# FFN hidden-state path: which block pairs go through the Strassen-style product, where their staged splits live, and the order of products, weight preparation and evacuation in the main loop

A Trainium2 kernel in Tile, reviewed for correctness before it was run.

## The reference

~~~python
import math
import jax, jax.numpy as jnp
from jax import lax
import numpy as np
D_MODEL = 1024
BATCH = 1
SEQ = 1024
DEPTH = 1
N_HEADS_A = 4
HEAD_QK = 64
HEAD_V = 2 * HEAD_QK
ATTN_WIDTH = N_HEADS_A * HEAD_V
Q_BLOCK = 128
CONV_WIDTH = 512
CONV_KERNEL = 31
Q_COLS = N_HEADS_A * 2 * HEAD_QK
K_COLS = N_HEADS_A * 2 * HEAD_QK
V_COLS = ATTN_WIDTH
GLU_COLS = 2 * CONV_WIDTH
GATE_COLS = 2 * D_MODEL
IN_COLS = Q_COLS + K_COLS + V_COLS + GLU_COLS + GATE_COLS
D_FF = ((8 * D_MODEL + 3 * 256 - 1) // (3 * 256)) * 256
N_BUCKETS = 32
MAX_EXACT = 16
MAX_DISTANCE = 128
EPS = 1e-6
NEG_INF = -1e30
kernel_name = 'hybrid_diffattn_conformer_adaln_block'
def rmsnorm(x, g):
    xf = x.astype(jnp.float32)
    y = xf * lax.rsqrt(jnp.mean(xf * xf, axis=-1, keepdims=True) + EPS)
    return y.astype(x.dtype) * g
def layernorm(x, g, b):
    xf = x.astype(jnp.float32)
    mu = jnp.mean(xf, axis=-1, keepdims=True)
    var = jnp.mean(jnp.square(xf - mu), axis=-1, keepdims=True)
    y = (xf - mu) * lax.rsqrt(var + EPS)
    return y.astype(x.dtype) * g + b
def t5_bucket(dist):
    n = jnp.maximum(dist, 0)
    large = MAX_EXACT + (jnp.log(jnp.maximum(n, 1).astype(jnp.float32) / MAX_EXACT)
                         / math.log(MAX_DISTANCE / MAX_EXACT)
                         * (N_BUCKETS - MAX_EXACT)).astype(jnp.int32)
    large = jnp.minimum(large, N_BUCKETS - 1)
    return jnp.where(n < MAX_EXACT, n, large)
def diff_attention(q, k, v, lam, rel_bias):
    b, s = q.shape[0], q.shape[1]
    nb = s // Q_BLOCK
    scale = HEAD_QK ** -0.5
    q1 = jnp.transpose(q[:, :, :, 0], (0, 2, 1, 3))
    q2 = jnp.transpose(q[:, :, :, 1], (0, 2, 1, 3))
    k1 = jnp.transpose(k[:, :, :, 0], (0, 2, 1, 3))
    k2 = jnp.transpose(k[:, :, :, 1], (0, 2, 1, 3))
    vh = jnp.transpose(v, (0, 2, 1, 3))
    q1b = jnp.moveaxis(q1.reshape(b, N_HEADS_A, nb, Q_BLOCK, HEAD_QK), 2, 0)
    q2b = jnp.moveaxis(q2.reshape(b, N_HEADS_A, nb, Q_BLOCK, HEAD_QK), 2, 0)
    starts = jnp.arange(nb, dtype=jnp.int32) * Q_BLOCK
    k_pos = jnp.arange(s, dtype=jnp.int32)
    def block(args):
        qa, qb, s0 = args
        q_pos = s0 + jnp.arange(Q_BLOCK, dtype=jnp.int32)
        dist = q_pos[:, None] - k_pos[None, :]
        bias = jnp.transpose(rel_bias[t5_bucket(dist)], (2, 0, 1)).astype(jnp.float32)
        causal = (dist >= 0)[None, None]
        s1 = jnp.einsum('bhqd,bhkd->bhqk', qa, k1).astype(jnp.float32) * scale + bias[None]
        s2 = jnp.einsum('bhqd,bhkd->bhqk', qb, k2).astype(jnp.float32) * scale + bias[None]
        p1 = jax.nn.softmax(jnp.where(causal, s1, NEG_INF), axis=-1)
        p2 = jax.nn.softmax(jnp.where(causal, s2, NEG_INF), axis=-1)
        w = (p1 - lam.astype(jnp.float32) * p2).astype(vh.dtype)
        return jnp.einsum('bhqk,bhkv->bhqv', w, vh)
    out = lax.map(block, (q1b, q2b, starts))
    out = jnp.moveaxis(out, 0, 2).reshape(b, N_HEADS_A, s, HEAD_V)
    return jnp.transpose(out, (0, 2, 1, 3))
def causal_depthwise_conv(u, w, bias):
    out = lax.conv_general_dilated(
        u, w[:, None, :], window_strides=(1,), padding=[(CONV_KERNEL - 1, 0)],
        dimension_numbers=('NWC', 'WIO', 'NWC'), feature_group_count=u.shape[-1])
    return out + bias
def setup_inputs(seed: int = 0) -> dict:
    key = jax.random.key(seed)
    ks = jax.random.split(key, 24)
    f = jnp.float32
    nrm = lambda k, shape, s: jax.random.normal(k, shape, f) * s
    L, D = DEPTH, D_MODEL
    return {
        'x': nrm(ks[0], (BATCH, SEQ, D), 1.0),
        'c': nrm(ks[1], (BATCH, D), 1.0),
        'w_ada': nrm(ks[2], (L, D, 6 * D), D ** -0.5),
        'b_ada': nrm(ks[3], (L, 6 * D), 0.02),
        'norm1_g': 1.0 + nrm(ks[4], (L, D), 0.02),
        'norm2_g': 1.0 + nrm(ks[5], (L, D), 0.02),
        'final_g': 1.0 + nrm(ks[6], (D,), 0.02),
        'w_in': nrm(ks[7], (L, D, IN_COLS), D ** -0.5),
        'lambda_q1': nrm(ks[8], (L, HEAD_QK), 0.1),
        'lambda_k1': nrm(ks[9], (L, HEAD_QK), 0.1),
        'lambda_q2': nrm(ks[10], (L, HEAD_QK), 0.1),
        'lambda_k2': nrm(ks[11], (L, HEAD_QK), 0.1),
        'rel_bias': nrm(ks[12], (N_BUCKETS, N_HEADS_A), 0.5),
        'attn_sub_g': 1.0 + nrm(ks[13], (L, HEAD_V), 0.02),
        'w_o_attn': nrm(ks[14], (L, ATTN_WIDTH, D), ATTN_WIDTH ** -0.5),
        'conv_w': nrm(ks[15], (L, CONV_KERNEL, CONV_WIDTH), CONV_KERNEL ** -0.5),
        'conv_b': nrm(ks[16], (L, CONV_WIDTH), 0.02),
        'conv_ln_g': 1.0 + nrm(ks[17], (L, CONV_WIDTH), 0.02),
        'conv_ln_b': nrm(ks[18], (L, CONV_WIDTH), 0.02),
        'w_o_conv': nrm(ks[19], (L, CONV_WIDTH, D), CONV_WIDTH ** -0.5),
        'b_o_conv': nrm(ks[20], (L, D), 0.02),
        'w_out': nrm(ks[21], (L, D, D), D ** -0.5),
        'w_ffn_in': nrm(ks[22], (L, D, 2 * D_FF), D ** -0.5),
        'w_ffn_out': nrm(ks[23], (L, D_FF, D), D_FF ** -0.5),
    }
def reference(x, c, w_ada, b_ada, norm1_g, norm2_g, final_g, w_in,
              lambda_q1, lambda_k1, lambda_q2, lambda_k2, rel_bias, attn_sub_g,
              w_o_attn, conv_w, conv_b, conv_ln_g, conv_ln_b, w_o_conv, b_o_conv,
              w_out, w_ffn_in, w_ffn_out):
    b, s, _ = x.shape
    c_act = jax.nn.silu(c)
    for l in range(DEPTH):
        ada = c_act @ w_ada[l] + b_ada[l]
        sh1, sc1, gt1, sh2, sc2, gt2 = [a[:, None, :] for a in jnp.split(ada, 6, axis=-1)]
        h = rmsnorm(x, norm1_g[l]) * (1.0 + sc1) + sh1
        proj = h @ w_in[l]
        q, k, v, glu, gates = jnp.split(
            proj, np.cumsum([Q_COLS, K_COLS, V_COLS, GLU_COLS]).tolist(), axis=-1)
        g_attn, g_conv = jnp.split(gates, 2, axis=-1)
        lam_init = 0.8 - 0.6 * math.exp(-0.3 * l)
        lam = (jnp.exp(jnp.sum(lambda_q1[l] * lambda_k1[l]))
               - jnp.exp(jnp.sum(lambda_q2[l] * lambda_k2[l])) + lam_init)
        q = q.reshape(b, s, N_HEADS_A, 2, HEAD_QK)
        k = k.reshape(b, s, N_HEADS_A, 2, HEAD_QK)
        v = v.reshape(b, s, N_HEADS_A, HEAD_V)
        a = diff_attention(q, k, v, lam, rel_bias)
        a = rmsnorm(a, attn_sub_g[l]) * (1.0 - lam_init)
        a = a.reshape(b, s, ATTN_WIDTH) @ w_o_attn[l]
        u_lin, u_gate = jnp.split(glu, 2, axis=-1)
        u = u_lin * jax.nn.sigmoid(u_gate)
        u = causal_depthwise_conv(u, conv_w[l], conv_b[l])
        u = jax.nn.silu(layernorm(u, conv_ln_g[l], conv_ln_b[l]))
        cv = u @ w_o_conv[l] + b_o_conv[l]
        y = jax.nn.sigmoid(g_attn) * a + jax.nn.sigmoid(g_conv) * cv
        x = x + gt1 * (y @ w_out[l])
        h2 = rmsnorm(x, norm2_g[l]) * (1.0 + sc2) + sh2
        fg, fu = jnp.split(h2 @ w_ffn_in[l], 2, axis=-1)
        x = x + gt2 * ((jax.nn.silu(fg) * fu) @ w_ffn_out[l])
    return rmsnorm(x, final_g)
_first_inputs = setup_inputs
def setup_inputs(seed=0):
    import zlib
    import numpy as np
    out = dict(_first_inputs(seed))
    spreads = {}
    factors = {'norm1_g': 8.0,
     'norm2_g': 4.084,
     'final_g': 2.721,
     'lambda_q1': 4.178,
     'lambda_k1': 8.0,
     'lambda_q2': 8.0,
     'attn_sub_g': 8.0,
     'conv_b': 8.0,
     'conv_ln_g': 8.0,
     'conv_ln_b': 8.0,
     'b_o_conv': 8.0}
    for name, (base, spread) in spreads.items():
        noise = np.random.default_rng([zlib.crc32(name.encode()), seed]).standard_normal(out[name].shape)
        drawn = base * np.exp(spread * noise) if base else spread * noise
        out[name] = __import__('jax').numpy.asarray(drawn.astype(out[name].dtype))
    for name, factor in factors.items():
        out[name] = (out[name] * factor).astype(out[name].dtype)
    return out
_narrow_inputs = setup_inputs
def setup_inputs(seed=0):
    out = dict(_narrow_inputs(seed))
    wider = {'final_g': 3.01,
     'lambda_q2': 12.0,
     'lambda_k2': 4.11,
     'attn_sub_g': 3.17,
     'conv_ln_g': 3.83,
     'conv_ln_b': 3.9}
    for name, times in wider.items():
        mean = out[name].mean()
        out[name] = (mean + times * (out[name] - mean)).astype(out[name].dtype)
    return out
_drawn_inputs = setup_inputs
def setup_inputs(seed=0):
    import zlib
    import numpy as np
    out = dict(_drawn_inputs(seed))
    spreads = {}
    factors = {}
    for name, (base, spread) in spreads.items():
        noise = np.random.default_rng([zlib.crc32(name.encode()), seed]).standard_normal(out[name].shape)
        drawn = base * np.exp(spread * noise) if base else spread * noise
        out[name] = __import__('jax').numpy.asarray(drawn.astype(out[name].dtype))
    for name, factor in factors.items():
        out[name] = (out[name] * factor).astype(out[name].dtype)
    return out
~~~

## The kernel before

This version passed the check below.

Parts that the change does not touch are left out, as marked.

~~~python
import math
from contextlib import ExitStack
from functools import partial
import concourse.bass as bass
import concourse.tile as tile
from concourse import mybir
from concourse.masks import make_identity
from concourse._compat import with_exitstack
F32 = mybir.dt.float32
F32R = mybir.dt.float32r
AF = mybir.ActivationFunctionType
ALU = mybir.AluOpType
AX = mybir.AxisListType
P = 128
S = 1024
D = 1024
KD = D // P
KH = KD // 2
H = 4
DQ = 64
CONV = 31
NCV = 4
DFF = 2816
NFF = DFF // P
EPS = 1e-6
LAM_INIT = 0.8 - 0.6 * math.exp(0.0)
N_BUCKETS = 32
HB = 512
NSLOT = 32
NXS = 7
E2A = 500
NAD = 3
NWV = 2
NXB = 9
WQ = (2, 2)
XA = 2
# ... lines 37 to 41 left out
KS = (5, 6)
QS = (0, 0, 2, 3, 3, 6, 7, 8)
EP = 2
NL = 2
AS = 1
W2 = 6
QL = 1
NCA = 1
NGA = 1
PLAN = [
    "W1 F9 S7,0 S7,1 F5 S6,0 W0 C5 S6,1 N6 N7 F5 S5,0 F4 S5,1 T3,0 T3,1 S4,0 F1 F2 S4,1 T3,2 T3,3 F4 N5 F2 C2 V3 N4 T2,0 S3 F1 T2,1 T2,2 F2 S2 N3 F6 N2 V2 T1,0 F1 Y1,0 T1,1 S1 S0 Y1,1 N0 F4 N1 Y1,2 V1 Y1,3 F5 C4 F1 T0,0 C5 F4 V0 Y0,0 F6 Y0,1 F6 Y0,2 Y0,3 C5 G0 G1",
    "W1 F9 S7,0 S7,1 W0 F5 F2 S6,0 S6,1 F5 N7 S5,0 C1 C1 N6 C3 S5,1 F5 T3,0 T3,1 F2 S4,0 T3,2 S4,1 T3,3 C1 F4 F1 C3 V3 F1 N4 N5 F2 T2,0 S2 T2,1 S3 T2,2 N3 F2 F2 C1 V2 F4 N2 T1,0 S1 T1,1 F1 Y1,0 N1 Y1,1 S0 Y1,2 F4 V1 N0 Y1,3 F5 T0,0 F2 C4 V0 F6 Y0,0 Y0,1 F6 Y0,2 C1 C1 G0 Y0,3 C3 G1",
    "W1 W0 F2 F9 S7,0 S7,1 F5 C1 S6,0 S6,1 N7 F6 N6 C2 S5,0 C2 S5,1 F4 F2 T3,0 T3,1 S4,0 S4,1 F1 T3,2 N5 T3,3 F4 N4 V3 T2,0 C1 F2 S3 T2,1 F2 S2 T2,2 C2 F2 N2 N3 V2 F5 T1,0 S1 T1,1 Y1,0 S0 F1 Y1,1 F1 N1 Y1,2 F3 V1 Y1,3 F5 C1 C4 N0 T0,0 F4 V0 Y0,0 F5 Y0,1 C5 Y0,2 F6 Y0,3 C2 C4 G0 G1 C2",
    "C1 F7 W0 S7,0 S7,1 F6 S6,0 F1 W1 S6,1 N6 F7 N7 S5,0 F3 C4 S5,1 F5 T3,0 T3,1 S4,0 T3,2 S4,1 N5 T3,3 N4 F3 V3 C2 F5 T2,0 T2,1 S3 S2 F1 T2,2 N3 N2 F2 V2 F3 F2 T1,0 S1 Y1,0 T1,1 S0 Y1,1 Y1,2 Y1,3 N0 C2 V1 N1 T0,0 F3 V0 C9 F3 Y0,0 F1 Y0,1 F6 F5 Y0,2 G0 G1 Y0,3",
]
WL = (2, 5, 9)
ORD = "100"
CG = (2, 4)
CO = (1, 2)
OAD = 2
AG = (0, 0, 0, 1, 0, 0, 1, 0, 1, 0, 0, 0, 2, 1, 0, 1)
WS = 2
OCH = False
WA = (0, 0, 0, 0, 4, 4, 5, 5, 7)
AO = (0, 0, 1, 0, 0, 0, 2, 0)
AW = ((1, 0, 0, 1, 0, 7, 3, 0), (0, 0, 0, 0, 0, 0, 0, 0))
NWB = 10
LEAD = 6
LEAD2 = 4
NST = 9
GP = 3
GB = ("A11", "S1", "S2", "S4", "S3", "A12", "A22")
CN = ((4, 0), (5, 0), (5, 1), (6, 0), (7, 0))
A_MAX = 2.0 ** 64 * (1.0 - 2.0 ** -24)
SQ_MAX = 2.0 ** 118 * (1.0 - 2.0 ** -20)
O_BADA = 0
O_N1G = 48
O_N2G = 56
O_FG = 64
O_CB = 72
O_LNG = 76
O_LNB = 80
O_BOC = 84
O_SUBG = 92
O_CW = 93
N_VEC = O_CW + NCV * CONV
@with_exitstack
def tile_hybrid_block(ctx: ExitStack, tc: tile.TileContext, xT, vecs, cvec, lamv, relb, bsel, bmask, jrev,
                      w_ada, w_v, w_in, w_oa, w_oc, w_out, w_fi, w_fo, outT):
    nc = tc.nc
    class Chain:
        def __init__(self):
            self.last = None
        def __call__(self, f, *args, **kw):
            if self.last is None:
                self.last = f(*args, **kw)
            else:
# ... lines 99 to 101 left out
    class Engine:
        def __init__(self, engine):
            self.engine, self.chain, self.last = engine, None, None
        def __getattr__(self, name):
            return partial(self.run, getattr(self.engine, name))
        def run(self, f, *args, **kw):
            self.last = self.chain(f, *args, **kw) if self.chain else f(*args, **kw)
            return self.last
    V, A, T, G = Engine(nc.vector), Engine(nc.scalar), Engine(nc.tensor), nc.gpsimd
    def in_order(on, engines):
        for e in engines:
            e.chain = Chain() if on else None
    const = ctx.enter_context(tc.tile_pool(name="const", bufs=1))
    wp = ctx.enter_context(tc.tile_pool(name="wp", bufs=2))
    tp = ctx.enter_context(tc.tile_pool(name="tp", bufs=4))
    sp = ctx.enter_context(tc.tile_pool(name="sp", bufs=NSLOT))
    dp = ctx.enter_context(tc.tile_pool(name="dp", bufs=1, space=bass.MemoryType.DRAM))
    def slot(name, dt=F32):
        return sp.tile([P, S], dt, tag="s4", name=name)
    def t2(name, dt=F32):
        return tp.tile([P, HB], dt, tag="t2", name=name)
# ... lines 123 to 127 left out
    def hf_sl(hf):
        return slice(hf * HB, (hf + 1) * HB)
    def split_hi(dst, src, scale=1.0):
        return A.activation(dst, src, AF.Copy, scale=scale)
    def split(hi, lo, src):
        split_hi(hi, src)
        V.tensor_tensor(out=lo, in0=src, in1=hi.bitcast(F32), op=ALU.subtract)
    def modulate(hi, lo, tmp, x, rstd, scale, shift):
        V.scalar_tensor_tensor(out=tmp, in0=x, scalar=scale, in1=rstd, op0=ALU.mult, op1=ALU.mult)
        A.activation(hi, tmp, AF.Identity, bias=shift)
        V.scalar_tensor_tensor(out=lo, in0=tmp, scalar=shift, in1=hi.bitcast(F32), op0=ALU.add, op1=ALU.subtract)
    class Weights:
        def __init__(self, src, n, name):
            self.src, self.n, self.name = src, n, name
        def load(self):
            self.raw = wp.tile([P, D], F32, tag="wraw", name=f"wr_{self.name}")
            if len(self.src.shape) == 3:
                k = self.src.shape[0]
                nc.sync.dma_start(self.raw[:, :self.n].rearrange("p (a n) -> p a n", a=k),
                                  self.src.rearrange("a p n -> p a n"))
            else:
                nc.sync.dma_start(self.raw[:, :self.n], self.src)
        def high(self):
            self.hi = wp.tile([P, D], F32R, tag="whi", name=f"wh_{self.name}")
            split_hi(self.hi[:, :self.n], self.raw[:, :self.n])
        def low(self):
            self.lo = wp.tile([P, D], F32R, tag="wlo", name=f"wl_{self.name}")
            V.tensor_tensor(out=self.lo[:, :self.n], in0=self.raw[:, :self.n], in1=self.hi.bitcast(F32)[:, :self.n],
                            op=ALU.subtract)
        def all(self):
            self.load()
            self.high()
            self.low()
            return self.hi, self.lo
    def load_w(src, n, name):
# ... lines 163 to 167 left out
    def gemm_cols(ps, w, acts, cs):
        n = len(acts)
        for k, (ah, al) in enumerate(acts):
            ks = slice(k * P, (k + 1) * P)
# ... lines 172 to 174 left out
    def sum_squares(st, m, src, n=KD, dve=False, one=False):
        sq = t2("sq")[:, 0:st.shape[-1]]
        if dve:
            last = V.tensor_tensor(out=sq, in0=src, in1=src, op=ALU.mult)
# ... lines 179 to 182 left out
        elif m < n - 1 or one:
            V.tensor_tensor(out=sum_squares.acc, in0=sum_squares.acc, in1=sq, op=ALU.add)
        if one and m == n - 1:
            T.matmul(st, ones, sum_squares.acc, start=True, stop=True)
        elif m >= n - 2 and not one:
            T.matmul(st, ones, sq if m == n - 1 else sum_squares.acc, start=(m == n - 2), stop=(m == n - 1))
        return last
    def rstd_from(pss, scale, after=None, new=None):
        if after is not None:
            table("natural_log", after)
        rs = []
        for ps in pss:
            r = (new or t2)("rstd")[:, 0:ps.shape[-1]]
            rs.append(r)
            lns = A.activation(r, ps, AF.Ln, bias=eps, scale=scale)
# ... lines 198 to 201 left out
    def col(g, k):
        return cols[:, g * KD + k:g * KD + k + 1]
    def ada_sum(g, k, ch, run=lambda f, *a, **kw: f(*a, **kw)):
        i = g * KD + k
        run(V.tensor_tensor_reduce, out=ch, in0=ch, in1=crow, scale=1.0, scalar=bada[:, i:i + 1], op0=ALU.mult,
# ... lines 207 to 212 left out
    def ada_fetch(pool, tag, bufs=1):
        if len(ada_todo) > KD:
            ch = pool.tile([P, D], F32, tag=tag, name="ada1", bufs=bufs)
            nc.sync.dma_start(ch, w_ada[ada_todo[0]])
            ada_in.append((ada_todo.pop(0), ch, (tag, bufs)))
    def ada_step(pool, n=1, fixed=False):
        for _ in range(n):
# ... lines 220 to 228 left out
    def conv_steps(p, n):
# ... lines 230 to 234 left out
        for a in range(S - n, -1, -n):
            src = u[p]
            acc = conv_pool[0].tile([P, n], F32, tag=f"cacc{n}", name="cacc", bufs=1)
# ... lines 238 to 260 left out
    GA = 2 * H + 2 * NCV
    vec = const.tile([P, N_VEC], F32, name="vec")
    nc.sync.dma_start(vec, vecs)
    ident = const.tile([P, P], F32, name="ident")
    ones = const.tile([P, P], F32, name="ones")
    G.memset(ones, 1.0)
    make_identity(nc, ident)
    small = const.tile([P, 16], F32, name="small")
# ... lines 269 to 273 left out
    crow = const.tile([P, D], F32, name="crow")
    nc.sync.dma_start(crow[0:1, :], cvec)
    bada = const.tile([P, 6 * KD], F32, name="bada")
# ... lines 277 to 280 left out
    pad = const.tile([P, 16], F32, name="pad")
    G.memset(pad, 0.0)
    cols = const.tile([P, 6 * KD], F32, name="cols")
# ... lines 284 to 290 left out
    psG = ctx.enter_context(tc.tile_pool(name="psG", bufs=2, space=bass.MemoryType.PSUM))
    def bankG(name):
        return psG.tile([P, HB], F32, tag="G", name=name)
    with tc.tile_pool(name="psS", bufs=2, space=bass.MemoryType.PSUM) as psS, \
            tc.tile_pool(name="psT", bufs=2, space=bass.MemoryType.PSUM) as psT:
        def bankT(name):
            return psT.tile([P, HB], F32, tag="T", name=name)
# ... lines 298 to 335 left out
        with tc.tile_pool(name="st", bufs=2) as st:
            def xtile(k, hf):
                t = st.tile([P, HB], F32, tag="xs", name=f"xs{k}", bufs=NXB)
                nc.sync.dma_start(t, xT[k][:, hf_sl(hf)])
                return t
            def ada_load(k):
                adas.append([])
                for g in range(2):
                    ch = st.tile([P, D], F32, tag="ada", name="adac", bufs=NAD)
                    nc.sync.dma_start(ch, w_ada[g, k])
                    adas[k].append(ch)
            def wv_load(k):
                wr = st.tile([P, D], F32, tag="wvr", name="wvr", bufs=NWV)
# ... lines 349 to 359 left out
            def wqk_load():
                for j in range(2):
                    raw = wp.tile([P, D], F32, tag="wraw", name="wqk")
                    nc.sync.dma_start(raw, w_in[j * H])
                    wqr.append(raw)
            def wqk_split(j):
                hi = wp.tile([P, D], F32R, tag="whi", name="wqkh")
                lo = wp.tile([P, D], F32R, tag="wlo", name="wqkl")
# ... lines 368 to 407 left out
            vps = [psS.tile([P, S], F32, tag="S", name="vacc") for _ in range(2)]
# ... lines 409 to 466 left out
            vps = [psS.tile([P, S], F32, tag="S", name="vacc") for _ in range(2)]
# ... lines 468 to 480 left out
        wt = ax.enter_context(tc.tile_pool(name="wt", bufs=8))
        Bw = wt.tile([P, H, 2 * P], F32, name="Bw", tag="Bw", bufs=1)
# ... lines 483 to 502 left out
        brow = dp.tile([H, 384], F32, name="brow")
# ... lines 504 to 515 left out
        class Proj:
            def __init__(self, col, begin, evac):
                self.begin, self.evac = begin, evac
                self.w = Weights(w_in[col], D, f"in{col}")
            def step(self, s):
                hf, k = divmod(s, KD)
                if s == 0:
# ... lines 523 to 549 left out
        def gate_proj(p):
            def begin():
                gts[p] = wt.tile([P, S], F32, tag="gt", name=f"gt{p}", bufs=1)
# ... lines 553 to 579 left out
        class Softmax:
            def __init__(self, h, i, qk):
                self.h, self.i, self.qk, self.n = h, i, qk, (i + 1) * P
                st = tp.tile([P, 16], F32, tag="mn", name="mn", bufs=4)
# ... lines 584 to 601 left out
            def run(self, j):
                mn, w0 = self.mn, self.w0
                if self.n > HB:
                    ps = psS.tile([P, S], F32, tag="S", name="sc")
                    self.scores(j, ps)
                    V.tensor_reduce(out=mn[:, 2 + j:3 + j], in_=ps[:, 0:w0], axis=AX.X, op=ALU.min)
                    e = wt.tile([P, S], F32, tag="e", name="e", bufs=4)
                    self.softmax(j, ps, e)
                    self.es.append(e)
                elif j == 0:
                    pt = psS.tile([P, S], F32, tag="S", name="sc")
                    et = wt.tile([P, S], F32, tag="e", name="e", bufs=4)
# ... lines 614 to 633 left out
        def turn(jp, t, ws):
# ... lines 635 to 645 left out
            th, tl = (wt.tile([P, n], F32R, tag=f"wt{n}", name=nm, bufs=2 if last else 6) for nm in ("wth", "wtl"))
# ... lines 647 to 745 left out
    with tc.tile_pool(name="ps2", bufs=6, space=bass.MemoryType.PSUM) as ps2, ExitStack() as fxs:
        sxs = ExitStack()
        sx = sxs.enter_context(tc.tile_pool(name="sx", bufs=NXS))
        def xslot(name, dt=F32):
            return sx.tile([P, S], dt, tag="x4", name=name)
        def bank(name):
            return ps2.tile([P, HB], F32, tag="B", name=name)
        conv_pool[0] = sx
        convs.extend(conv_steps(p, S) for p in range(NCA, NCV))
        class ConvNorm:
            def means(self):
                advance(convs, S)
                self.mus = []
                acc = sx.tile([P, S], F32, tag=f"cacc{S}", name="csum", bufs=1)
# ... lines 760 to 802 left out
        stages = dict(zip(CN, (cn.means, cn.center, squares, cn.scales, cn.finish)))
        def ga(m, w, low):
            y.append(xslot(f"y{m}"))
            for hf in range(2):
# ... lines 807 to 810 left out
                if hf == 0:
                    low()
                    if m == NGA:
                        split_a(range(AS, H))
        def oa(m0, w, low):
            for i, m in enumerate((m0, m0 + 1)):
                for hf in range(2):
# ... lines 818 to 821 left out
                    if i == 0 and hf == 1:
                        low()
        def gc(m, w, low):
            sgcs.append(slot(f"sgc{m}"))
            for hf in range(2):
# ... lines 827 to 867 left out
        h2acts = []
        def oc(m0, w, low):
            for i, m in enumerate((m0, m0 + 1)):
                yh = slot(f"yh{m}", F32R)
# ... lines 872 to 914 left out
        x1_d = dp.tile([KD, P, S], F32, name="x1_d")
        g_d = dp.tile([NFF, P, S], F32, name="g_d")
        gs_d = dp.tile([NST * 7, P, S], F32R, name="gs_d")
        acts = {}
        fx, ada_last = [], []
        def fslot(name, dt=F32):
            return fx[0].tile([P, S], dt, tag="raw", name=name, bufs=2)
        def act_block(name, j, src):
            t = slot(f"{name}_{j}", F32R)
            acts.setdefault(name, []).append(t)
            split(t[:, :HB], t[:, HB:], src)
        def apply0(m):
            norms[0].apply(m)
            act_block("A11" if m < KH else "A12", m % KH, x1[m][:, :HB])
        def wo(i, w, low):
            hf, m = divmod(i, KD)
            hs = hf_sl(hf)
            if i == 0:
                ada_step(None, len(ada_in), OCH)
                sxs.close()
                fx.append(fxs.enter_context(tc.tile_pool(name="fx", bufs=1)))
                for _ in range(2):
                    ada_fetch(fx[0], "raw", 2)
            if hf == 0:
                x1.append(slot(f"x1_{m}"))
                nc.sync.dma_start(x1[m], xT[m])
            low()
            ps = bank("wo")
            gemm_half(ps, w, yacts, hf)
            if i == KD + WS:
                norms[0].stat()
            V.scalar_tensor_tensor(out=x1[m][:, hs], in0=ps, scalar=col(2, m), in1=x1[m][:, hs],
                                   op0=ALU.mult, op1=ALU.add)
            G.dma_start(x1_d[m][:, hs], x1[m][:, hs])
            norms[hf].add(m)
            ada_step(fx[0], AW[hf][m], OCH)
            if hf:
                for j in range(WA[m], WA[m + 1]):
                    apply0(j)
            if i == 2 * KD - 2:
                pairs[0].load()
                pairs[1].load()
                for n in range(LEAD):
                    prepare(n)
        class Pair:
            PRODUCTS = (("A11", "B11", "X"), ("S1", "T1", "Z"), ("S2", "T2", "X"), ("S4", "B22", "Z"),
                        ("S3", "T3", "X"), ("A12", "B21", "Y"), ("A22", "T4", "X"))
            n = HB
            def __init__(self, i):
                self.i = i
                self.up = i % 2 == 1
                self.f = i // 2 * 2
                self.w, self.banks, self.kept = {}, {}, {}
            def shape(self, ap):
                return ap
            def raw(self, odd):
                if odd:
                    return fx[0].tile([P, D], F32, tag="raw", name="rawu", bufs=2)
                return wp.tile([P, D], F32, tag="wraw", name="rawg")
            def load(self):
                raw = []
                for n in range(2):
                    raw.append(self.raw(self.up))
                    nc.sync.dma_start(raw[n], w_fi[self.f + n + (NFF if self.up else 0)])
                (b11, b21), (b12, b22) = ((t[:, :HB], t[:, HB:]) for t in raw)
                self.b = dict(B11=b11, B21=b21, B12=b12, B22=b22)
            def source(self, name):
                b, n = self.b, self.n
                if name == "T1":
                    self.t = fx[0].tile([P, S], F32, tag="tt", name="tt", bufs=2)
                if name[0] == "T":
                    b[name] = self.shape(self.t[:, n:2 * n] if name == "T3" else self.t[:, :n])
                    x, y = dict(T1=("B12", "B11"), T2=("B22", "T1"), T3=("B22", "B12"), T4=("B21", "T2"))[name]
                    V.tensor_tensor(out=b[name], in0=b[x], in1=b[y], op=ALU.subtract)
                return b[name]
            def prepare(self, p):
                self.low(self.high(p))
            def high(self, p):
                name = self.PRODUCTS[p][1]
                src = self.b[name] if name in self.b else self.source(name)
                w = self.w[name] = weight_block()
                split_hi(self.shape(w[:, :self.n]), src)
                return w, src
            def low(self, part):
                w, src = part
                n = self.n
                V.tensor_tensor(out=self.shape(w[:, n:2 * n]), in0=src, in1=self.shape(w[:, :n].bitcast(F32)),
                                op=ALU.subtract)
            def blocks(self, name):
                return acts[name]
            def product(self, p, part=None):
                an, bn, x = self.PRODUCTS[p]
                part = part or range(self.n // P)
                if part[0] == 0:
                    self.first = x not in self.banks
                first = self.first
                if first and part[0] == 0:
                    self.banks[x] = bank("f" + x.lower())
                w = self.w[bn]
                for k in part:
                    a = self.blocks(an)[k]
                    ks = slice(k * P, (k + 1) * P)
                    ls = slice(self.n + k * P, self.n + (k + 1) * P)
                    mm3(self.banks[x], w[:, ks], w[:, ls], a[:, :HB], a[:, HB:], first and k == 0,
                        k == self.n // P - 1, skip_group_check=not first)
            def keep(self, name, x):
                self.kept[name] = t2("kept" + name)
                A.activation(self.kept[name], self.banks[x], AF.Copy)
            def out(self, hf, n, x, kept=None):
                sg = hidden[self.f + n] = hidden.get(self.f + n) or slot(f"g{self.f + n}")
                sg, ps = sg[:, hf_sl(hf)], self.banks[x]
                if not self.up:
                    if kept:
                        V.tensor_tensor(out=sg, in0=ps, in1=self.kept[kept], op=ALU.add)
# ... lines 1029 to 1033 left out
                    ps = t
                V.tensor_tensor(out=sg, in0=ps, in1=sg, op=ALU.mult)
            def evacuate(self, p):
                if p == 0:
                    self.keep("a", "X")
                elif p == 1:
                    self.keep("c", "Z")
                elif p == 2:
                    self.keep("b", "X")
                elif p == 3:
                    self.out(0, 1, "Z", "b")
                elif p == 4:
                    self.out(1, 1, "X", "c")
                    self.store(1)
                elif p == 5:
                    self.out(0, 0, "Y", "a")
                else:
                    self.out(1, 0, "X")
                    self.store(0)
            def store(self, n):
                f = self.f + n
                if self.up and f >= 2 * NST:
                    G.dma_start(g_d[f], hidden[f])
        class Group(Pair):
            n = GP * P
            OUT = ((0, 0, "X"), (1, 1, "Z"), (0, 1, "X"), (0, 1, "Z"), (1, 1, "X"), (0, 0, "Y"), (1, 0, "X"))
            def __init__(self, i):
                super().__init__(i)
                self.g, self.m = i // (KD // 2), i % (KD // 2) * 2
            def shape(self, ap):
                return ap.rearrange("p (a n) -> p a n", n=P)
            def load(self):
                b = []
                for n in range(2):
                    raw = self.raw(self.up)
                    c0 = self.g * 2 * self.n
                    nc.sync.dma_start(raw[:, :2 * self.n], w_fo[self.m + n][:, c0:c0 + 2 * self.n])
                    t = raw[:, :2 * self.n].rearrange("p (a h n) -> p h a n", h=2, n=P)
                    b.append((t[:, 0], t[:, 1]))
                (b11, b21), (b12, b22) = b
                self.b = dict(B11=b11, B21=b21, B12=b12, B22=b22)
            def blocks(self, name):
                return gacts[self.g][name]
            def evacuate(self, p):
                hf, n, x = self.OUT[p]
                t = x1[self.m + n][:, hf_sl(hf)]
                V.scalar_tensor_tensor(out=t, in0=self.banks[x], scalar=col(5, self.m + n), in1=t, op0=ALU.mult,
                                       op1=ALU.add)
        def g_steps(i):
            a11, a21 = (hidden[2 * i][:, hf_sl(hf)] for hf in range(2))
            a12, a22 = (hidden[2 * i + 1][:, hf_sl(hf)] for hf in range(2))
            def put(name, src):
                t = slot("gst", F32R)
                split(t[:, :HB], t[:, HB:], src)
                G.dma_start(gs_d[i * 7 + GB.index(name)], t)
            def summed(name, out, x, y, op=ALU.subtract):
                def f():
                    t = out if out is not None else t2("gs1")
                    V.tensor_tensor(out=t, in0=x, in1=y, op=op)
                    put(name, t)
                return f
            return [lambda: put("A12", a12), lambda: put("A22", a22), lambda: put("A11", a11),
                    summed("S1", None, a21, a22, ALU.add), summed("S3", a21, a11, a21), summed("S2", a11, a22, a21),
                    summed("S4", a12, a12, a11)]
        hidden = {}
        pairs = [Pair(i) for i in range(NFF)]
        order = [(pairs[j], p) for p in (0, 5, 1, 2, 3, 4, 6) for j in range(2)]
        order += [(g, p) for g in pairs[2:] for p in range(7)]
        nblock, nfx = [0], [NWB - 4]
        def weight_block():
            n = nblock[0] % (nfx[0] + 4)
            nblock[0] += 1
            if n < nfx[0]:
                return fx[0].tile([P, D], F32R, tag="wb", name="wb", bufs=NWB - 4)
            return wp.tile([P, D], F32R, tag="whi" if n % 2 else "wlo", name="wbp")
        def prepare(n):
            if n < len(order):
                order[n][0].prepare(order[n][1])
        def both(*ns):
            parts = [(order[n][0], order[n][0].high(order[n][1])) for n in ns]
            for g, part in parts:
                g.low(part)
        def staged(*stages):
            for i in range(KH + len(stages) - 1):
                for k, f in enumerate(stages):
                    if 0 <= i - k < KH:
                        f(i - k)
        def new_block(name):
            acts[name] = [None] * KH
        sums1 = {}
        def scale1(j):
            for m in (j, KH + j):
                norms[1].scale(m)
            acts["S1"][j] = slot(f"S1_{j}", F32R)
            t = sums1[j] = two[j % 2].t[:, HB:]
            V.tensor_tensor(out=t, in0=x1[j][:, HB:], in1=x1[KH + j][:, HB:], op=ALU.add)
            A.activation(acts["S1"][j][:, :HB], t, AF.Identity, bias=bsum[:, j:j + 1])
            for m in (j, KH + j):
                norms[1].shift(m)
        def low1(j):
            t = acts["S1"][j]
            V.scalar_tensor_tensor(out=t[:, HB:], in0=sums1[j], scalar=bsum[:, j:j + 1],
                                   in1=t[:, :HB].bitcast(F32), op0=ALU.add, op1=ALU.subtract)
        def high(name, j, src):
            t = acts[name][j] = slot(f"{name}_{j}", F32R)
            split_hi(t[:, :HB], src)
        def low(name, j, src):
            t = acts[name][j]
            V.tensor_tensor(out=t[:, HB:], in0=src, in1=t[:, :HB].bitcast(F32), op=ALU.subtract)
        def sums(j):
            a11, a21, a22 = x1[j][:, :HB], x1[j][:, HB:], x1[KH + j][:, HB:]
            V.tensor_tensor(out=a21, in0=a11, in1=a21, op=ALU.subtract)
            V.tensor_tensor(out=a11, in0=a22, in1=a21, op=ALU.subtract)
            high("S2", j, a11)
        def sum4(j):
            a12 = x1[KH + j][:, :HB]
            V.tensor_tensor(out=a12, in0=a12, in1=x1[j][:, :HB], op=ALU.subtract)
            high("S4", j, a12)
        def blocks(name, get):
            new_block(name)
            staged(lambda j: high(name, j, get(j)), lambda j: low(name, j, get(j)))
        jobs += [(oc, m, Weights(w_oc[m:m + 2], D, f"oc{m}")) for m in range(0, KD, 2)]
        jobs.extend((wo, i, Weights(w_out[i % KD], D, f"wo{i}")) for i in range(2 * KD))
# ... lines 1157 to 1162 left out
        def products(p):
            for k in range(KH):
                for g in two:
                    g.product(p, (k,))
        def evacuations(p):
            for g in two:
                g.evacuate(p)
        both(6, 7, 8, 9)
        two[0].product(0)
        norms[1].stat()
        two[1].product(0)
        evacuations(0)
        new_block("S1")
        for g in two:
            g.product(5)
        staged(scale1, low1)
        products(1)
        new_block("S2")
        staged(sums, lambda j: low("S2", j, x1[j][:, :HB]))
        evacuations(5)
        evacuations(1)
        products(2)
        new_block("S4")
        staged(sum4, lambda j: low("S4", j, x1[KH + j][:, :HB]))
        evacuations(2)
        products(3)
# ... lines 1189 to 1193 left out
        both(10, 11)
        blocks("S3", lambda j: x1[j][:, HB:])
        evacuations(3)
        for g in two:
            g.product(4)
        both(12, 13)
        blocks("A22", lambda j: x1[KH + j][:, HB:])
        evacuations(4)
        for g in two:
            g.product(6)
        both(14, 15)
        evacuations(6)
        prepare(16)
        nprep = 17
        gacts = {}
        x1 = []
        ORDER = [a for a, b, x in Pair.PRODUCTS]
        wanted = [(g, name, k) for g in range(NST // GP) for name in ORDER for k in range(GP)]
        def fetch_blocks(group, n):
            while n and wanted and wanted[0][0] == group:
                n -= 1
                g, name, k = wanted.pop(0)
                if g == 1 and GP <= GP * ORDER.index(name) + k < GP + NWB - 6:
                    t = fx[0].tile([P, D], F32R, tag="wb", name="gbw", bufs=NWB - 4)
                else:
                    t = slot("gb", F32R)
                nc.gpsimd.dma_start(t, gs_d[(g * GP + k) * 7 + GB.index(name)])
                gacts.setdefault(g, {}).setdefault(name, []).append(t)
        def x1r():
            x1.append(slot(f"x1r{len(x1)}"))
            nc.sync.dma_start(x1[-1], x1_d[len(x1) - 1])
        seq = pairs + [Group(i) for i in range(NST // GP * KD // 2)]
        order += [(g, p) for g in seq[NFF:] for p in range(7)]
        late = g_steps(0)
        for n, (g, p) in enumerate(order):
            if n < 14:
                continue
            i = n // 7
            first = i < NFF
            if p == (1 if first else 3) and i + 2 < len(seq):
                seq[i + 2].load()
            for _ in range(2):
                if nprep < len(order) and nprep <= n + (LEAD if nprep < 7 * NFF else LEAD2):
                    nfx[0] = NWB - 4 if nprep < 7 * NFF else 2
                    prepare(nprep)
                    nprep += 1
            g.product(p)
            if first:
                if g.up and p == 4 and g.i // 2 < NST:
                    late = g_steps(g.i // 2)
                for _ in range(2 if n < 18 else 1):
                    if late:
                        late.pop(0)()
            g.evacuate(p)
            if first:
                if not g.up and p == 5 and ada_todo and g.i >= 4:
                    (c, k), ch = ada_todo.pop(0), slot("ada2")
                    nc.sync.dma_start(ch, w_ada[c, k])
                    ada_last.append((c, k, ch))
                if g.up and p == 2 and ada_last:
                    ada_sum(*ada_last.pop(0))
                if i == NFF - 1:
                    fetch_blocks(0, GP)
                    if p >= 5:
                        x1r()
            else:
                if i < NFF + 4 and len(x1) < KD:
                    x1r()
                if g.m == 2 and p == 0:
                    fetch_blocks(g.g + 1, 7)
                elif g.m == KD - 2:
                    fetch_blocks(g.g + 1, GP)
        in_order(False, (T, V, A))
        def fetch(f):
            raw = slot(f"gl{f}", F32R)
            nc.sync.dma_start(raw.bitcast(F32), g_d[f])
            return raw
        def g_split(f, raw):
            hi = slot(f"gh{f}", F32R)
            split(hi, raw, raw.bitcast(F32))
            return hi, raw
        grp = list(range(2 * NST, NFF))
        n = len(grp)
        raws = [fetch(f) for f in grp]
        g_acts = [g_split(f, raw) for f, raw in zip(grp, raws)]
        wl = []
        for q in range(0, KD, S // (n * P)):
            nm = S // (n * P)
            lo = slot("fol", F32R)
            hi = slot("foh", F32R)
            raw = wp.tile([P, D], F32, tag="wraw", name="for")
            nc.sync.dma_start(raw.rearrange("p (m c) -> p m c", m=nm),
                              w_fo[q:q + nm, :, grp[0] * P:(grp[0] + n) * P].rearrange("m p c -> p m c"))
            split(hi, lo, raw)
            for i in range(nm):
                wl.append((hi[:, i * n * P:(i + 1) * n * P], lo[:, i * n * P:(i + 1) * n * P]))
        parts = (slice(0, HB), slice(HB, HB + HB // 2), slice(HB + HB // 2, S))
        stf, accs, lasts, rest = {}, {}, {}, []
        def fg(m):
            return vec[:, O_FG + m:O_FG + m + 1]
        def weighted(hs, m):
            return hs != parts[-1] or m < KD - 2
        def end(hs, engine):
            sums = [accs[hs]] + (rest if hs == parts[-1] else [])
            for i, t in enumerate(sums):
                T.matmul(stf[hs], ones, t, start=(i == 0), stop=(i == len(sums) - 1))
            r = rstd_from([stf[hs]], 1.0 / D, lasts[hs], fslot)[0]
            for m in range(KD):
                t = x1[m][:, hs]
                if weighted(hs, m):
                    engine.tensor_tensor(out=t, in0=t, in1=r, op=ALU.mult)
                else:
                    V.scalar_tensor_tensor(out=t, in0=t, scalar=fg(m), in1=r, op0=ALU.mult, op1=ALU.mult)
                (nc.scalar if m % 2 and hs == parts[-1] else nc.sync).dma_start(outT[m][:, hs], t)
        for i, hs in enumerate(parts):
            nt = hs.stop - hs.start
            stf[hs] = bankG("stf")[:, 0:nt]
            one = hs != parts[-1]
            for m in range(KD):
                ps = bank("fo")[:, 0:nt]
                gemm_cols(ps, wl[m], g_acts, hs)
                if i and m == EP:
                    end(parts[i - 1], G)
                t = x1[m][:, hs]
                V.scalar_tensor_tensor(out=t, in0=ps, scalar=col(5, m), in1=t, op0=ALU.mult, op1=ALU.add)
                sq = (t2 if m else fslot)("sq")[:, 0:nt]
                if one or m < KD - 1:
                    sqi = A.activation(sq, t, AF.Square)
# ... lines 1322 to 1327 left out
                else:
                    rest.append(sq)
                if m == (KD - 3 if one else KD - 2):
                    lasts[hs] = sqi
# ... lines 1332 to 1349 left out
def kernel(x, c, w_ada, b_ada, norm1_g, norm2_g, final_g, w_in, lambda_q1, lambda_k1, lambda_q2, lambda_k2,
# ... lines 1351 to 1374 left out
    named = [
        ("xT", xT), ("vecs", vecs), ("cvec", np.ascontiguousarray(c[0])), ("lamv", lamv), ("relb", np.ascontiguousarray(asn(rel_bias))),
        ("bsel", sel), ("bmask", mask), ("jrev", np.ascontiguousarray(np.eye(P, dtype=np.float32)[::-1])), ("w_ada", wada), ("w_v", wv), ("w_in", wi),
        ("w_oa", slabs(asn(w_o_attn)[0])), ("w_oc", slabs(asn(w_o_conv)[0])), ("w_out", slabs(asn(w_out)[0])),
        ("w_fi", slabs(asn(w_ffn_in)[0])), ("w_fo", slabs(asn(w_ffn_out)[0])),
    ]
    nc = bacc.Bacc("TRN2", target_bir_lowering=False, num_devices=1)
    arrays, args = {}, []
    for n, a in named:
        arrays[f"in_{n}"] = a
        args.append(nc.dram_tensor(f"in_{n}", a.shape, mybir.dt.from_np(a.dtype), kind="ExternalInput").ap())
    out = nc.dram_tensor("out_0_dram", (KD, P, S), F32, kind="ExternalOutput").ap()
# ... lines 1387 to 1392 left out
~~~

## The change

The nine hidden pairs that take the fast seven-product path to the output projection become pairs 1 to 9. Pairs 0 and 10 now go through DRAM to the plain GEMM at the end, so the loop starts with no staging work left over from the first pair. Four of the seven staged blocks of each pair borrow buffers from the weight ring, and in the pair phase the ring cycles through two fewer buffers to make room. Each trip now issues its product first, then the high halves of upcoming weights and of one staged block, then the evacuation, then the low halves. Reloads of the residual are spread over the first groups.

~~~diff
--- before.py
+++ after.py
@@ -67,9 +67,10 @@
 AW = ((1, 0, 0, 1, 0, 7, 3, 0), (0, 0, 0, 0, 0, 0, 0, 0))
 NWB = 10
 LEAD = 6
 LEAD2 = 4
-NST = 9
+STR = range(1, 10)
+NST = len(STR)
 GP = 3
 GB = ("A11", "S1", "S2", "S4", "S3", "A12", "A22")
 CN = ((4, 0), (5, 0), (5, 1), (6, 0), (7, 0))
 A_MAX = 2.0 ** 64 * (1.0 - 2.0 ** -24)
@@ -1051,9 +1052,9 @@
                     self.out(1, 0, "X")
                     self.store(0)
             def store(self, n):
                 f = self.f + n
-                if self.up and f >= 2 * NST:
+                if self.up and f // 2 not in STR:
                     G.dma_start(g_d[f], hidden[f])
         class Group(Pair):
             n = GP * P
             OUT = ((0, 0, "X"), (1, 1, "Z"), (0, 1, "X"), (0, 1, "Z"), (1, 1, "X"), (0, 0, "Y"), (1, 0, "X"))
@@ -1065,9 +1066,9 @@
             def load(self):
                 b = []
                 for n in range(2):
                     raw = self.raw(self.up)
-                    c0 = self.g * 2 * self.n
+                    c0 = 2 * P * STR[0] + self.g * 2 * self.n
                     nc.sync.dma_start(raw[:, :2 * self.n], w_fo[self.m + n][:, c0:c0 + 2 * self.n])
                     t = raw[:, :2 * self.n].rearrange("p (a h n) -> p h a n", h=2, n=P)
                     b.append((t[:, 0], t[:, 1]))
                 (b11, b21), (b12, b22) = b
@@ -1081,21 +1082,26 @@
                                        op1=ALU.add)
         def g_steps(i):
             a11, a21 = (hidden[2 * i][:, hf_sl(hf)] for hf in range(2))
             a12, a22 = (hidden[2 * i + 1][:, hf_sl(hf)] for hf in range(2))
-            def put(name, src):
-                t = slot("gst", F32R)
-                split(t[:, :HB], t[:, HB:], src)
-                G.dma_start(gs_d[i * 7 + GB.index(name)], t)
-            def summed(name, out, x, y, op=ALU.subtract):
+            def step(name, src, x=None, y=None, op=ALU.subtract):
                 def f():
-                    t = out if out is not None else t2("gs1")
-                    V.tensor_tensor(out=t, in0=x, in1=y, op=op)
-                    put(name, t)
+                    t = src
+                    if x is not None:
+                        t = src if src is not None else t2("gs1")
+                        V.tensor_tensor(out=t, in0=x, in1=y, op=op)
+                    if name in ("A11", "S1", "S4"):
+                        b = slot("gst", F32R)
+                    else:
+                        b = fx[0].tile([P, D], F32R, tag="wb", name="gstw", bufs=NWB - 4)
+                    split_hi(b[:, :HB], t)
+                    def rest():
+                        V.tensor_tensor(out=b[:, HB:], in0=t, in1=b[:, :HB].bitcast(F32), op=ALU.subtract)
+                        G.dma_start(gs_d[(i - STR[0]) * 7 + GB.index(name)], b)
+                    return rest
                 return f
-            return [lambda: put("A12", a12), lambda: put("A22", a22), lambda: put("A11", a11),
-                    summed("S1", None, a21, a22, ALU.add), summed("S3", a21, a11, a21), summed("S2", a11, a22, a21),
-                    summed("S4", a12, a12, a11)]
+            return [step("A12", a12), step("A22", a22), step("A11", a11), step("S1", None, a21, a22, ALU.add),
+                    step("S3", a21, a11, a21), step("S2", a11, a22, a21), step("S4", a12, a12, a11)]
         hidden = {}
         pairs = [Pair(i) for i in range(NFF)]
         order = [(pairs[j], p) for p in (0, 5, 1, 2, 3, 4, 6) for j in range(2)]
         order += [(g, p) for g in pairs[2:] for p in range(7)]
@@ -1223,29 +1229,31 @@
             x1.append(slot(f"x1r{len(x1)}"))
             nc.sync.dma_start(x1[-1], x1_d[len(x1) - 1])
         seq = pairs + [Group(i) for i in range(NST // GP * KD // 2)]
         order += [(g, p) for g in seq[NFF:] for p in range(7)]
-        late = g_steps(0)
+        late = []
         for n, (g, p) in enumerate(order):
             if n < 14:
                 continue
             i = n // 7
             first = i < NFF
             if p == (1 if first else 3) and i + 2 < len(seq):
                 seq[i + 2].load()
+            g.product(p)
+            if first and g.up and p == 4 and g.i // 2 in STR:
+                late = g_steps(g.i // 2)
+            lows = []
             for _ in range(2):
-                if nprep < len(order) and nprep <= n + (LEAD if nprep < 7 * NFF else LEAD2):
-                    nfx[0] = NWB - 4 if nprep < 7 * NFF else 2
-                    prepare(nprep)
+                if nprep < len(order) and nprep <= n + (LEAD if n < 16 else LEAD - 1 if nprep < 7 * NFF else LEAD2):
+                    nfx[0] = NWB - 6 if nprep < 7 * NFF else 2
+                    h = order[nprep][0]
+                    lows.append(partial(h.low, h.high(order[nprep][1])))
                     nprep += 1
-            g.product(p)
-            if first:
-                if g.up and p == 4 and g.i // 2 < NST:
-                    late = g_steps(g.i // 2)
-                for _ in range(2 if n < 18 else 1):
-                    if late:
-                        late.pop(0)()
+            if late:
+                lows.append(late.pop(0)())
             g.evacuate(p)
+            for f in lows:
+                f()
             if first:
                 if not g.up and p == 5 and ada_todo and g.i >= 4:
                     (c, k), ch = ada_todo.pop(0), slot("ada2")
                     nc.sync.dma_start(ch, w_ada[c, k])
@@ -1256,9 +1264,9 @@
                     fetch_blocks(0, GP)
                     if p >= 5:
                         x1r()
             else:
-                if i < NFF + 4 and len(x1) < KD:
+                if p in (3, 5) and len(x1) < KD:
                     x1r()
                 if g.m == 2 and p == 0:
                     fetch_blocks(g.g + 1, 7)
                 elif g.m == KD - 2:
@@ -1271,9 +1279,9 @@
         def g_split(f, raw):
             hi = slot(f"gh{f}", F32R)
             split(hi, raw, raw.bitcast(F32))
             return hi, raw
-        grp = list(range(2 * NST, NFF))
+        grp = [f for f in range(NFF) if f // 2 not in STR]
         n = len(grp)
         raws = [fetch(f) for f in grp]
         g_acts = [g_split(f, raw) for f, raw in zip(grp, raws)]
         wl = []
@@ -1281,10 +1289,11 @@
             nm = S // (n * P)
             lo = slot("fol", F32R)
             hi = slot("foh", F32R)
             raw = wp.tile([P, D], F32, tag="wraw", name="for")
-            nc.sync.dma_start(raw.rearrange("p (m c) -> p m c", m=nm),
-                              w_fo[q:q + nm, :, grp[0] * P:(grp[0] + n) * P].rearrange("m p c -> p m c"))
+            for i in range(0, n, 2):
+                nc.sync.dma_start(raw.rearrange("p (m c) -> p m c", m=nm)[:, :, i * P:(i + 2) * P],
+                                  w_fo[q:q + nm, :, grp[i] * P:(grp[i] + 2) * P].rearrange("m p c -> p m c"))
             split(hi, lo, raw)
             for i in range(nm):
                 wl.append((hi[:, i * n * P:(i + 1) * n * P], lo[:, i * n * P:(i + 1) * n * P]))
         parts = (slice(0, HB), slice(HB, HB + HB // 2), slice(HB + HB // 2, S))
~~~

## The check

The check is the build for the chip, then a run in the instruction-level simulator with its race detector on. The run must end, and the outputs must be finite and agree with the reference within bounds. The ways it can end:

A. it passes
B. a data race: two accesses to the same memory (SBUF, PSUM or DRAM) that nothing orders, a PSUM bank conflict among them
C. a semaphore race: a wait that different increments can meet, or an increment or clear that is not ordered with a wait and can change what the wait sees
D. deadlock or hang: instructions wait on each other for ever, whether the build finds the cycle, the simulator stops, or the run times out
E. NaN or inf turns up in an output or on the way
F. wrong values: finite, but they differ from the reference by more than the check allows
G. a read of memory that was never written or still holds another tile's data, or an access out of bounds
H. the build refuses the kernel: no space, an operand or instruction that the hardware rules do not allow, or a check of the builder such as low-precision accumulation
I. the chip stops the program with an error

## The review, before the run

**Index shift.** `STR = range(1, 10)` gives `NST` = 9.
- The `gs_d` write index `(i - STR[0]) * 7 + GB.index(name)` covers 0 to 62 of 63. The reader uses `(g * GP + k) * 7`, relative to the same base.
- `c0 = 2 * P * STR[0] + ...` is 256 + 768g, ending at 2560 of 2816. Column block `a, h` is therefore f = 2(1+3g+a)+h, which matches.
- `grp` is [0, 1, 20, 21], so n = 4 as before. The two weight DMAs fill columns 0–255 and 256–511 of each 512-wide `m` part. Both destination and source are [128, 2, 256], and `raw` is fully written before `split`.
- `store` now also fires for f = 0 and 1. In the interleaved order (0,5,1,2,3,4,6), `hidden[1]` is complete after product 4 and `hidden[0]` after product 6, where the stores sit.

**Staged steps.** `late` starts at p = 4 of an up pair, one step per trip.
- A12 needs evacuation 3, A22 needs 4, A11 needs 5, and S1 needs 6. Each was issued in an earlier trip.
- S3, S2 and S4 overwrite a21, a11 and a12 in place. Each `rest` runs at the end of its own trip, before a later step changes its source. The evacuation between writes another half or another tile.
- `gs1` is held across `keep("a")`. That makes two of four `t2` buffers, since the previous pair's kept tiles are spent.
- The last steps run at n = 137 to 143, and the first fetch of group 0 is at n = 147.

**Weight ring, the least trusted place.** `wb` has 6 buffers; `whi` and `wlo` have 2 each.
- Blocks 0–16 used modulus 10, so 10–15 are `wb` and 16 is `wlo`. From 17 the modulus is 8: 17–19 `wb`, 20 `wlo`, 21 `whi`, 22 `wlo`, 23 `whi`.
- At n = 14 the live `wb` blocks are 15, 17 and 18. At n = 15 the live `wlo` blocks are 16 and 20. At n = 17 they are 20 and 22.
- In steady state product n precedes the preparation of n+5, so five consecutive blocks are live. At most four are `wb`, two `wlo`, two `whi`.
- That leaves two `wb` for `gstw`, which come in pairs (A12/A22, S3/S2). A further one waits only for a DMA whose inputs precede it, so no cycle forms.
- From block 154 the modulus is 6 with lead 4. At n = 161, 162 and 163 plus four `gbw` make six. At n = 149 nothing is prepared, yet 150–153 are ready.

**Raw loads.** At p = 1, `seq[i + 2].load()` is now issued before the preparation of product 6, which still reads B21. The new tile waits for that read, and nothing in that read depends on the load. The earlier version already had this order at n = 15.

**Temporaries in `tt`.** T2 overwrites T1, and T4 overwrites T2, only after the earlier low half was issued. The double preparations at n = 14 and 15 are B22/T3 and B21/T4, which do not conflict.

**Slots (32).** 28 activation blocks are live in the pair phase.
- At p = 3 the old `hidden[f+1]`, the S4 stage and the new `hidden[f+3]` make 31. `hidden[f]` was last read by the S4 subtraction.
- At p = 5, two hidden tiles, `ada2` and a draining stage make 32.
- In the groups, 21 + 3 + 8 residuals is 32, the old peak.

**Residual reloads.** `x1[0]` and `x1[1]` load at n = 152 and 153. The others load at 157, 159, 164, 166, 171 and 173. Groups first need them from n = 161, 168 and 175, so no index is missing.

**Safe.** PSUM bank use keeps its product/evacuate order. No pool or tag grew. DMA against compute on `wb` and DRAM tiles is ordered by Tile. The arithmetic is the same split, with different pairs on each path.

Chances: A 91, B 1, C 0.5, D 3.5, E 0.5, F 2, G 0.5, H 1, I 0.
Forecast: A

## The result

The version passed the check. It also gave the right result on a Trainium2 chip.

## Which parts matter

Each of these was run through the same check:

- the change without its part at lines 1275 to 1286 (from `grp = list(range(2 * NST, NFF))`) of the kernel before: produced NaN or inf ("NonfiniteError: g_d_3193 has 131072 nan elements, 100%")

## Why

The pass rests on every user of the pair numbering moving together, and on two tight rings whose waits only point at work that can proceed.

**Which pairs go where.** `STR` is pairs 1 to 9. `if self.up and f // 2 not in STR` sends hidden slabs 0, 1, 20 and 21 to `g_d`, and `grp = [f for f in range(NFF) if f // 2 not in STR]` fetches exactly those. The run with lines 1275 to 1286 left as before decides this. There `grp` is 18 to 21, and no store writes `g_d[18]` or `g_d[19]`. The check stopped with "g_d_3193 has 131072 nan elements, 100%", and 131072 is 128 × 1024, one whole slab. That run reverts the list and the weight DMAs together, so it does not test the two-piece DMA alone.

**The fast path's base.** The writer uses `(i - STR[0]) * 7`, so pair 9 ends at row 62 of 63. The weight column starts at `c0 = 2 * P * STR[0] + ...`. Without the first offset, pair 9 would reach row 69. Without the second, groups would multiply by the weights of other hidden blocks, giving finite wrong values. Neither was run.

**In-place sums.** S3 overwrites a21, S2 overwrites a11 and S4 overwrites a12. One step is popped per trip, and its `rest` runs in the same trip through `lows`. So A11's low half, made at p = 6, is issued before S2 changes a11 at p = 2 of the next pair. Holding A11's `rest` past that subtraction would subtract the high half of the old value from the new one. Not run.

**The `wb` ring.** It has six buffers. `nfx[0] = NWB - 6` makes the cycle eight blocks, four of them `wb`. Five consecutive blocks are live after a preparation, at most four of them `wb`, which leaves two for `gstw`. The staged tiles in this ring come in pairs, A12 with A22 and S3 with S2. A third would wait for an earlier store to `gs_d`, whose inputs are already issued. In the groups, two weight blocks and four `gbw` make six.

**The raw loads.** This is a place where a waiter stands before its holder's last reader in code order. At p = 1, `seq[i + 2].load()` needs the raw tiles of pair i. Product 6's T4 reads `B21` from one of them, and with a lead of five it is prepared just after the load in the same trip. The load waits on the sync queue. T4 runs on the vector engine and needs T2 and the old tile, nothing from the new load. The new data is first wanted when product 0 of pair i + 2 is prepared, in the next pair. The old version had the same order at n = 15.

**Residual reloads.** Two loads fall at n = 152 and 153, then one each at 157, 159, 164, 166, 171 and 173. Groups need further pairs of tiles from n = 161, 168 and 175. One reload fewer would have left an index missing from `x1`. Not run.

**Not settled.** Only one part was removed in a run. The slot and ring counts are hand counts; the passing run shows that execution ends, not how much margin remains or whether the new order is faster.

## On a chip

This version also gave the right result on a Trainium2 chip, so the simulator pass does not stand alone. The staged blocks are written to and read from `gs_d` on the same GpSimd queue, and the Trainium skill's page "DMA: Bandwidth & Descriptors" says a shared queue does not order a read after a write; only the completion semaphore does. That wait is generated rather than written in this code, and nothing shown says how many chip runs were made or at what speed.

## The review in hindsight

The forecast was right. The deciding steps were following `STR` through the `gs_d` index, `c0`, `store` and `grp` with actual numbers, and counting the `wb` ring per trip. Its line that `grp` is [0, 1, 20, 21] and that `store` now fires for f = 0 and 1 is exactly the coupling that the run without that part broke.

It also noticed that the load at p = 1 now precedes the last read of `B21`, and closed that by finding nothing in that read which depends on the load. It found the earlier precedent at n = 15, which strengthens the argument.

A small flaw is that it never said what would happen if one of the coupled lines had stayed behind. Only leaving `grp` behind, together with its weight DMAs, was run; for the other places the consequence of a stale line remains arithmetic.

## What to carry to other kernels

When a range of work items is shifted rather than resized, list every place that turned the old range into an index: the store condition, the staging condition and its first pair, the reader's list, the scratch row and the weight column. A count that stays the same can hide a missed place: here `grp` had four entries either way, and the stale list named two slabs that nobody had written. In the simulator that shows as NaN filling a whole slab. For data passed through DRAM, check that the reader waits for the writer's completion, since sharing a queue does not order them.
